# A change to a kernel

A Trainium2 kernel in raw Bass. Each change is traced through the code before it is run; then its result is given, and at the end why.

## The inputs

From the reference program:

~~~python
D_MODEL = 1024
BATCH = 1
SEQ = 256
DEPTH = 2
ROPE_THETA = 500000.0
NORM_EPS = 1e-6
LN_EPS = 1e-5
Q_BLOCK = 128
N_EVEN = (DEPTH + 1) // 2
N_ODD = DEPTH // 2
A_WIDTH = D_MODEL // 2
A_QK_DIM = 64
A_HEADS = A_WIDTH // (2 * A_QK_DIM)
A_V_DIM = 2 * A_QK_DIM
A_ROT = A_QK_DIM // 4
B_WIDTH = D_MODEL // 2
B_GROUPS = 4
B_GROUP_CH = B_WIDTH // B_GROUPS
B_CHUNK = 128
EVEN_IN = 3 * A_WIDTH + 2 * B_WIDTH
C_WIDTH = D_MODEL // 2
C_WINDOWS = (2, 4, 8, 16)
C_GROUPS = len(C_WINDOWS)
C_GROUP_CH = C_WIDTH // C_GROUPS
D_HEADS = 8
D_NOPE = 64
D_ROPE = 32
D_V = 64
D_Q_RANK = 384
D_KV_RANK = 256
D_WIDTH = D_HEADS * D_V
ODD_IN = C_WIDTH + D_Q_RANK + D_KV_RANK + D_ROPE
FFN_DENSE = 2816
N_EXPERTS = 8
TOP_K = 2
FFN_EXPERT = 3584
kernel_name = "hybrid_diffattn_sgu_pool_mla_moe"
~~~

The reference program's inputs, by name, type and shape:

~~~text
x: float32 [1, 256, 1024]
norm_mix_even: float32 [1, 1024]
w_in_even: float32 [1, 1024, 2560]
lam_q1: float32 [1, 64]
lam_k1: float32 [1, 64]
lam_q2: float32 [1, 64]
lam_k2: float32 [1, 64]
subln_g: float32 [1, 128]
sgu_ln_g: float32 [1, 512]
sgu_ln_b: float32 [1, 512]
sgu_w: float32 [1, 4, 128, 128]
sgu_b: float32 [1, 4, 128]
w_out_even: float32 [1, 1024, 1024]
norm_ffn_even: float32 [1, 1024]
ffn_wg: float32 [1, 1024, 2816]
ffn_wu: float32 [1, 1024, 2816]
ffn_wd: float32 [1, 2816, 1024]
norm_mix_odd: float32 [1, 1024]
w_in_odd: float32 [1, 1024, 1184]
pool_w: float32 [1, 4, 128, 128]
pool_scale: float32 [1, 512]
q_norm_g: float32 [1, 384]
w_uq: float32 [1, 384, 768]
kv_norm_g: float32 [1, 256]
w_ukv: float32 [1, 256, 1024]
w_out_odd: float32 [1, 1024, 1024]
norm_ffn_odd: float32 [1, 1024]
router: float32 [1, 1024, 8]
moe_wg: float32 [1, 8, 1024, 3584]
moe_wu: float32 [1, 8, 1024, 3584]
moe_wd: float32 [1, 8, 3584, 1024]
final_norm: float32 [1024]
~~~

## The kernel

This version passes the check below. Parts that the changes do not touch are left out, as marked.

~~~python
import math
from contextlib import ExitStack
import numpy as np
import concourse.bass as bass
from concourse import mybir
F32 = mybir.dt.float32
F32R = mybir.dt.float32r
I32 = mybir.dt.int32
ALU = mybir.AluOpType
ACT = mybir.ActivationFunctionType
AX = mybir.AxisListType
P = 128
D = 1024
S = 256
T = S // P
KC = D // P
NORM_EPS = 1e-6
LN_EPS = 1e-5
MAPS = 8
A_HEADS, A_QK, A_HALF = 4, 64, 8
D_QK, D_NOPE, D_HALF, D_V = 96, 64, 16, 64
A_SCALE = A_QK ** -0.5
D_SCALE = D_QK ** -0.5
# ... lines 24 to 40 left out
def constants():
# ... lines 42 to 60 left out
    bands = np.concatenate([band[:P], band[P:, :, P:]], axis=2)
    return table, np.ascontiguousarray(bands)
# ... lines 63 to 70 left out
def trunk(nc, A, consts_d, bands_d, out):
# ... lines 72 to 117 left out
    quanta = [(u, k) for u, unit in enumerate(units) for k in range(unit.quanta)]
    RING1, RING2, NQ = 4, 7, 4
    ORDER = []
    for f in range(FB):
        ORDER += [("gate", f), ("up", f)]
        if f:
            ORDER.append(("down", f - 1))
    ORDER.append(("down", FB - 1))
    UI = len(ORDER)
    QI = 4 * UI
    AHEAD = 2 * NQ
    assert UI % RING2 == 0 and QI % NQ == 0 and U1 % RING1 == 0
    pos_of = {o: n for n, o in enumerate(ORDER)}
# ... lines 131 to 137 stand in the diff
    for name, k in (("norm_mix_even", KC), ("norm_ffn_even", KC), ("norm_mix_odd", KC), ("norm_ffn_odd", KC),
                    ("q_norm_g", 3), ("kv_norm_g", 2), ("subln_g", 1)):
        GCOLS[name] = n
        n += k
    NG = n
    def first(name, i=0):
        return units[groups[name][i]].first
    def end(name, i=0):
        return units[groups[name][i]].first + units[groups[name][i]].quanta
    with ExitStack() as ctx:
        def sbuf(name, shape, dt=F32, on=ctx):
            return on.enter_context(nc.sbuf_tensor(name, [P] + list(shape), dt))
        def sem(name):
# ... lines 151 to 165 left out
        xt_hi = sbuf("xt_hi", [KC, S], F32R, on=turned)
        xt_lo = sbuf("xt_lo", [KC, S], F32R, on=turned)
# ... lines 168 to 181 left out
        qT = sbuf("qT", [MAPS, S], on=even)
        kT = sbuf("kT", [MAPS, S], on=even)
        e = sbuf("e", [MAPS, S], on=even)
        eT = sbuf("eT", [T, MAPS, P], on=even)
# ... lines 186 to 203 left out
        proj2 = sbuf("proj2", [T, 1184], on=odd)
        qT2 = sbuf("qT2", [MAPS, S], on=odd)
        kT2 = sbuf("kT2", [MAPS, S], on=odd)
        e2 = sbuf("e2", [MAPS, S], on=odd)
        eT2 = sbuf("eT2", [T, MAPS, P], on=odd)
        qf = sbuf("qf", [T, MAPS, D_QK], on=odd)
        kv = sbuf("kv", [T, MAPS, 2 * D_NOPE], on=odd)
        pool_w = sbuf("pool_w_sb", [4, P], on=odd)
        pool_s = sbuf("pool_s", [4], on=odd)
# ... lines 213 to 230 left out
        taken = [0]
        def small(*shape):
            a = taken[0]
            taken[0] += math.prod(shape)
            flat_part = xn[:, 1, a:taken[0]]
            if len(shape) == 2:
                return flat_part.rearrange("p (a b) -> p a b", a=shape[0])
            return flat_part.rearrange("p (a b c) -> p a b c", a=shape[0], b=shape[1])
        lg, top, rank, sel, gate, gtmp, place = (small(T, NE) for _ in range(7))
        cmp1, cmp2 = small(T, NE, NE), small(T, NE, NE)
        over, wts = small(4, NE), small(T, 4)
        rows, valid, more = small(T, ITEMS), small(T, ITEMS), small(T, 15)
        e_first = xn[:, 0, :].rearrange("p (m k) -> p m k", m=MAPS)
        kf = xn[:, :, 0:768].rearrange("p t (m d) -> p t m d", m=MAPS)
        bands = eT2[:, :, :, :].rearrange("p t m q -> p (t m q)")[:, 0:4 * 384].rearrange("p (g s) -> p g s", g=4)
        pooledT = qf[:, :, :, :].rearrange("p t m d -> p (t m d)")[:, 0:4 * S].rearrange("p (g s) -> p g s", g=4)
        qf_junk = qf[:, :, :, :].rearrange("p t m d -> p t (m d)")
        ps = ctx.enter_context(nc.psum_tensor("ps", [P, 8, 512], F32))
        flat = ps[:, :, :].rearrange("p b n -> p (b n)")
        xs = nc.dram_tensor("xs", (ITEMS + 1, P, D), F32, kind="Internal").ap()
        def st(name, k=0, n=None):
            at, w = dict(SSQ=(0, 8), MS=(8, 8), ROOT=(16, 8), NEGMAX=(24, 8), ESUM=(32, 8), MAX=(40, 8), EINV=(48, 8),
                         SUM=(56, 2), NEGMU=(58, 2), VSQ=(60, 2), LDOT=(62, 2), LEXP=(64, 2), NLAM=(66, 1), TMP=(67, 1),
                         JUNK=(68, 1), MARK=(69, 1), LEFT=(70, 1), NEGMAX1=(72, 8), ESUM1=(80, 8),
                         EINV1=(88, 8), RSTD=(96, 2), LNBIAS=(98, 2), RSTDQK=(100, 4),
                         SUBC=(104, 1), TABLE=(105, 1))[name]
            return stats[:, at + k:at + k + (w if n is None else n)]
        def con(name):
            a, b = CONST[name]
            return table[:, a:b]
        ident = con("ident")
        def slot(s):
            return ring_a[:, s] if s < RING1 else ring_b[:, s - RING1]
        ident_in, const_in, x_in, lead_gain_in, grow_in, gain_in, even_in, bands_in, odd_in, rw_in = map(sem, (
            "ident_in", "const_in", "x_in", "lead_gain_in", "grow_in", "gain_in", "even_in", "bands_in", "odd_in", "rw_in"))
# ... lines 266 to 268 left out
        t_ready = [sem("t_ready0"), sem("t_ready1")]
        t_free = [sem("t_free0"), sem("t_free1")]
        t_head, evacuated, kv_first = map(sem, ("t_head", "evacuated", "kv_first"))
# ... lines 272 to 307 left out
        def filled(k):
            return t_ready[k % 2], k // 2 + 1
        def emptied(k):
            return t_free[k % 2], k // 2 + 1
        def fbank(k):
            return k % 2 if fills["mix_odd"] <= k < fills["mix_odd"] + 4 else 6 + k % 2
        EV = dict(q=1, k=2, vb=3, ub=4, v=5, cq=6, ckv=7, uq0=8, uq1=9, ukv0=10, ukv1=11, pool=12)
# ... lines 315 to 388 left out
        def _(pool):
            def gains(*parts):
                at = 0
                for v, w in parts:
                    pool.dma_start(gain[:, at:at + w], v.partition_broadcast(P)).then_inc(gain_in, 16)
                    at += w
# ... lines 395 to 401 left out
            pool.dma_start(rw[:, :, :], A["router"][0].rearrange("(c p) n -> p c n", p=P)).then_inc(rw_in, 16)
# ... lines 403 to 418 left out
            pool.dma_start(bands, bands_d).then_inc(bands_in, 16)
            pool.dma_start(pool_w[:, :, :], A["pool_w"][0].rearrange("g c d -> c g d")).then_inc(odd_in, 16)
            with nc.allow_non_contiguous_dma("512 words, once"):
                pool.dma_start(pool_s[:, :], A["pool_scale"][0].rearrange("(g d) -> d g", d=P)).then_inc(odd_in, 16)
# ... lines 423 to 450 left out
            def extras():
# ... lines 452 to 458 left out
                settle(g.tensor_tensor(one, over[:, 1, :].rearrange("p (u b) -> p u b", u=1).to_broadcast([P, EXTRA, NE]),
                                     nth, ALU.subtract))
# ... lines 461 to 472 left out
            def token_rows():
# ... lines 474 to 485 left out
                def larger(out_, x, y, n):
                    settle(g.tensor_tensor(d[:, :, 0:n], x, y, ALU.subtract))
# ... lines 488 to 499 left out
                settle(g.tensor_tensor(row_f[:, :, 0:1], row_f[:, :, 0:1], row_f[:, :, 1:2], ALU.subtract))
                g.tensor_scalar(row_of[:, :, :], row_f[:, :, :], -1.0, None, ALU.add).then_inc(rows_done, 1)
            def kept_gates():
                kept = NE - 1
                settle(g.memset(valid[:, :, kept:NE], 0.0))
                for n in range(2):
                    settle(g.tensor_tensor(valid[:, :, 0:kept], rows[:, :, 0:kept], row_f[:, :, n:n + 1].to_broadcast(
                        [P, T, kept]), ALU.subtract))
# ... lines 508 to 541 left out
        def _(act):
            split = [0]
            heads_made = [0]
            copy = nc.scalar.activation
# ... lines 546 to 550 left out
            def hi_upto(n):
                while split[0] < min(n, Q1):
                    q = split[0]
                    u, k = quanta[q]
                    w = units[u].quantum
                    if u == 0 and k < units[0].quanta - 1:
                        act.wait_ge(first_in[k], 16)
                    elif u == 0 or k == 0:
                        act.wait_ge(loaded[u % RING1], 16 * (u // RING1 + 1))
                    if q >= NQ:
                        act.wait_ge(q_used, q - NQ + 1)
                    copy(w_hi[:, q % NQ, 0:w], slot(u % RING1)[:, k * w:(k + 1) * w], ACT.Copy).then_inc(hi_done, 1)
                    split[0] += 1
            def norm_sums(srcs, junk):
                for c, src in enumerate(srcs):
                    copy(junk[c], src, ACT.Square, accum_out=st("SSQ", c, 1)).then_inc(ssq_done, 1)
            def half_sums(half, tiles=range(T), junk=xn):
                for t in tiles:
                    cols = slice(512 * half, 512 * half + 512)
                    copy(junk[:, t, cols], h[:, t, cols], ACT.Square,
                         accum_out=st("SSQ", 2 * half + t, 1)).then_inc(ssq_done, 1)
            def root(n, w, at=0):
                act.wait_ge(ms_done, n)
                copy(st("ROOT", at, w), st("MS", at, w), ACT.Sqrt).then_inc(root_done, 1)
            def head(name, f, dst, chunks=2, base=0, g=None, each=None):
# ... lines 576 to 579 left out
                if g is None:
                    ins = copy(dst[:, c0:c0 + chunks, :], src, ACT.Copy, scale=1.0 if each is None else each)
                else:
                    for c in range(chunks):
                        at = GCOLS[g] + 2 * f + c
                        ins = copy(dst[:, c0 + c, :], src[:, c, :], ACT.Copy, scale=gcol[:, at:at + 1])
                ins.then_inc(t_head, 1)
            def head_tile(name, t, each=1.0):
                k = fills[name] + t
                act.wait_ge(*filled(k))
                copy(xt_hi[:, 4:8, P * t:P * (t + 1)], ps[:, 6 + k % 2, :].rearrange("p (c s) -> p c s", c=4), ACT.Copy,
                     scale=each).then_inc(t_head, 1)
            def evac(k, dst, src):
                act.wait_ge(*filled(k))
                copy(dst, src, ACT.Copy).then_inc(t_free[k % 2], 1)
            def qk_even(name, f, to, w):
                k = fills[name] + f
                m = 2 * (f % 4)
                evac(k, to[0:w, m:m + 2, :], ps[0:w, 6 + k % 2, :].rearrange("p (m s) -> p m s", m=2))
            def exponentials(L, ee, qt, maps):
# ... lines 600 to 602 left out
                for m in maps:
                    ins = copy(mine[:, m, 0:w], mine[:, m, 0:w], ACT.Exp, bias=st(neg, m, 1), accum_out=st(total, m, 1))
                return ins
            act.wait_ge(ident_in, 16)
            copy(st("TABLE"), ident[:, 0:1], ACT.Copy)
            act.wait_ge(lead_gain_done, 1)
            for f in range(4):
                head("mix_even", f, xt_hi, g="norm_mix_even")
# ... lines 611 to 617 left out
            for t in range(T):
                ins = copy(proj[:, t, 0:512], ps[:, t, :], ACT.Copy, scale=st("RSTD", t, 1))
            ins.then_inc(evacuated, 1)
            hi_upto(end("k") + 2)
            k = fills["sgu_w"]
            evac(k, sgu_wT[:, :, :], ps[:, 6 + k % 2, :].rearrange("p (g q) -> p g q", g=4))
            hi_upto(end("k") + 3)
            act.wait_ge(q_used, end("k"))
            for t in range(T):
                ins = copy(proj[:, t, 512:1024], ps[:, 2 + t, :], ACT.Copy, scale=st("RSTD", t, 1))
            ins.then_inc(evacuated, 1)
# ... lines 629 to 634 left out
            for t in range(T):
                ins = copy(proj[:, t, 2048:2560], ps[:, t, :], ACT.Gelu_apprx_tanh, scale=st("RSTD", t, 1),
                           accum_out=st("SUM", t, 1))
            ins.then_inc(evacuated, 1)
            act.wait_ge(mu_done, 1)
            for t in range(T):
                copy(e[:, 2 * t:2 * t + 2, :], proj[:, t, 2048:2560].rearrange("p (a s) -> p a s", a=2),
# ... lines 642 to 646 left out
            copy(st("LEXP"), st("LDOT"), ACT.Exp).then_inc(lam_exp, 1)
# ... lines 648 to 652 left out
            for t in range(T):
                ins = copy(proj[:, t, 1536:2048], ps[:, 2 + t, :], ACT.Gelu_apprx_tanh, scale=st("RSTD", t, 1))
            ins.then_inc(evacuated, 1)
# ... lines 656 to 659 left out
            evac(k, eT[:, 0, 4:8, :], ps[:, 6 + k % 2, :].rearrange("p (m s) -> p m s", m=4))
# ... lines 661 to 667 left out
            for t in range(T):
                ins = copy(proj[:, t, 1024:1536], ps[:, t, :], ACT.Copy, scale=st("RSTD", t, 1))
            ins.then_inc(evacuated, 1)
# ... lines 671 to 673 left out
            evac(k, eT[:, 1, 0:4, :], ps[:, 6 + k % 2, :].rearrange("p (m s) -> p m s", m=4))
# ... lines 675 to 685 left out
            for f in range(2):
                head("ffn", f, xt_hi, g="norm_ffn_even")
# ... lines 688 to 691 left out
            for f in range(2, 4):
                head("ffn", f, xt_hi, g="norm_ffn_even")
            root(5, 2)
            for f, w in enumerate(widths):
# ... lines 696 to 700 left out
                copy(x, x, ACT.Silu).then_inc(fsilu, 1)
# ... lines 702 to 705 left out
                copy(f_hi[:, f % 2, 0:c, :], x, ACT.Copy).then_inc(f_head, 1)
# ... lines 707 to 709 left out
            for f in range(2):
                head("mix_odd", f, xt_hi, g="norm_mix_odd")
# ... lines 712 to 716 left out
            for f in range(2, 4):
                head("mix_odd", f, xt_hi, g="norm_mix_odd")
# ... lines 719 to 722 left out
            for t in range(T):
                ins = copy(proj2[:, t, 512:512 + CQ], ps[:, 2 + t, 0:CQ], ACT.Copy, scale=st("RSTD", t, 1))
            ins.then_inc(evacuated, 1)
            act.wait_ge(evacuated, EV["cq"])
            norm_sums([proj2[:, t, 512:512 + CQ] for t in range(T)], [qf_junk[:, t, 0:CQ] for t in range(T)])
# ... lines 728 to 732 left out
            for t in range(T):
                ins = copy(proj2[:, t, 896:1184], ps[:, 4 + t, 0:288], ACT.Copy, scale=st("RSTD", t, 1))
            ins.then_inc(evacuated, 1)
            act.wait_ge(evacuated, EV["ckv"])
            for t in range(T):
                copy(qf_junk[:, t, 0:CKV], proj2[:, t, 896:896 + CKV], ACT.Square,
# ... lines 739 to 746 left out
            for t in range(T):
                copy(qf[:, t, :, :].rearrange("p m d -> p (m d)"), flat[:, 1024 * t:1024 * t + 768], ACT.Copy,
                     scale=st("RSTDQK", t, 1)).then_inc(evacuated, 1)
            hi_upto(first("ukv") + 4)
            for t in range(T):
                act.wait_ge(*((kv_first, 1) if t == 0 else (q_used, end("ukv"))))
                src = flat[:, 2048 * (1 - t):2048 * (1 - t) + 1024].rearrange("p (m d) -> p m d", m=MAPS)
                copy(kf[:, t, :, 0:D_NOPE], src[:, :, 0:D_NOPE], ACT.Copy, scale=st("RSTDQK", 2 + t, 1))
                copy(kv[:, t, :, D_NOPE:2 * D_NOPE], src[:, :, D_NOPE:2 * D_NOPE], ACT.Copy,
                     scale=st("RSTDQK", 2 + t, 1)).then_inc(evacuated, 1)
            b = first("pool")
            hi_upto(b + 4)
            qk_even("qk_d", 0, qT2, D_QK)
            qk_even("qk_d", 2, qT2, D_QK)
            hi_upto(b + 5)
            act.wait_ge(xs_cleared, 16)
            qk_even("qk_d", 4, kT2, D_QK)
# ... lines 764 to 785 stand in the diff
            exponentials(1, e2, 1, range(4, 8)).then_inc(exped, 1)
            for f in range(0, 4, 2):
                k = fills["p1_d"] + f
                evac(k, eT2[:, f // 2, 4 * (f % 2):4 * (f % 2) + 4, :],
                     ps[:, 6 + k % 2, :].rearrange("p (m s) -> p m s", m=4))
            hi_upto(b + 7)
            head_tile("od", 0)
            hi_upto(b + 8)
            head_tile("od", 1)
            hi_upto(end("oo_att", 0) + 3)
            copy(st("TABLE"), ident[:, 0:1], ACT.Sqrt)
            act.wait_ge(h_done, 3)
            half_sums(0)
            hi_upto(Q1)
            evac(fills["router"], xT[:, 0:2, :], ps[:, 6 + fills["router"] % 2, :].rearrange("p (c s) -> p c s", c=2))
            act.wait_ge(h_done, 4)
            half_sums(1, (0,))
            k = fills["router"] + 2
            evac(k, xT[:, 4:6, :], ps[:, 6 + k % 2, :].rearrange("p (c s) -> p c s", c=2))
# ... lines 805 to 807 left out
            copy(wts[:, :, 1:2], wts[:, :, 0:1], ACT.Exp).then_inc(top_exp, 1)
            assert split[0] == Q1
            def expert_head(i, q):
# ... lines 811 to 815 left out
                nc.scalar.activation(w_hi[:, (Q1 + q) % NQ, 0:1024], slot(j % RING2)[:, 1024 * k:1024 * k + 1024],
                                     ACT.Copy).then_inc(hi_done, 1)
            def gathered_heads(n):
                act.wait_ge(gathered, 2 * (n + 1))
                nc.scalar.activation(xg_hi[:, :, :], ps[:, 0:2, :].rearrange("p b (c s) -> p (b c) s", s=P),
                                     ACT.Copy).then_inc(xg_head, 2)
            def first_heads(b):
                act.wait_ge(gathered, b + 1)
                nc.scalar.activation(xg_hi[:, 4 * b:4 * b + 4, :], ps[:, b, :].rearrange("p (c s) -> p c s", s=P),
                                     ACT.Copy).then_inc(xg_head, 1)
            def y_rows(i, half):
# ... lines 827 to 829 left out
                nc.scalar.activation(y_kept[:, 512 * half:512 * half + 512], ps[:, 4 + half, :],
                                     ACT.Copy).then_inc(y_out, 1)
            def y_heads(i):
                for n in range(PIECES):
# ... lines 834 to 837 left out
                    nc.scalar.activation(y_rows_out[:, piece_cols[n]], piece_of_y[n], ACT.Copy).then_inc(y_copied, 1)
            def item_heads(i, start, by_product):
# ... lines 840 to 846 left out
                def hT_heads(f):
                    act.wait_ge(hT_ready, FB * i + f + 1)
                    nc.scalar.activation(hT_hi[:, f % 2], ps[:, 7, :].rearrange("p (c s) -> p c s", c=4),
                                         ACT.Copy).then_inc(hT_head, 1)
                for f in range(FB):
# ... lines 852 to 854 left out
                    if by_product and f == 1:
                        act.wait_ge(pickT_ready, i - NE + 2)
                        nc.scalar.activation(pickT[:, :], ps[:, 6, 0:S], ACT.Copy).then_inc(pickT_done, 1)
# ... lines 858 to 877 left out
            copy(st("MARK"), ident[:, 0:1], ACT.Copy).then_inc(y_out, 1)
# ... lines 879 to 890 left out
            copy(st("TABLE"), ident[:, 0:1], ACT.Sqrt)
            y_heads(extra_count + NE - 1)
            for n in range(PIECES):
                for t in range(T):
                    act.wait_ge(last_added, T * n + t + 1)
                    copy(tokens[:, t, piece_cols[n]], h[:, t, piece_cols[n]], ACT.Square,
# ... lines 897 to 900 left out
            copy(xn[:, 1, :], xn[:, 1, :], ACT.Copy, scale=st("ROOT", 1, 1)).then_inc(out_ready1, 1)
        @block.vector
        def _(dve):
# ... lines 904 to 910 left out
            def lo_upto(n):
                while split[0] < min(n, Q1):
# ... lines 913 to 916 left out
                    v.tensor_tensor(w_lo[:, q % NQ, 0:w], slot(u % RING1)[:, k * w:(k + 1) * w],
                                    w_hi[:, q % NQ, 0:w].bitcast(F32), ALU.subtract).then_inc(lo_done, 1)
# ... lines 919 to 937 left out
            def rest(name, f, dst, chunks=2, base=0, g=None, each=None):
                k = fills[name] + f
                heads_seen[0] += 1
                dve.wait_ge(t_head, heads_seen[0])
                src = ps[:, fbank(k), 0:256 * chunks].rearrange("p (c s) -> p c s", c=chunks)
                hi, lo = (d[:, base + 2 * f:base + 2 * f + chunks, :] for d in dst)
                if g is not None:
                    for c in range(chunks):
                        at = GCOLS[g] + 2 * f + c
                        ins = v.scalar_tensor_tensor(out=lo[:, c, :], in0=src[:, c, :], scalar=gcol[:, at:at + 1],
                                                     in1=hi[:, c, :].bitcast(F32), op0=ALU.mult, op1=ALU.subtract)
                elif each is not None:
                    ins = v.scalar_tensor_tensor(out=lo, in0=src, scalar=each, in1=hi.bitcast(F32), op0=ALU.mult,
                                                 op1=ALU.subtract)
                else:
                    ins = v.tensor_tensor(lo, src, hi.bitcast(F32), ALU.subtract)
                ins.then_inc(t_free[k % 2], 1)
            def rest_tile(name, t, each=None):
                k = fills[name] + t
                heads_seen[0] += 1
                dve.wait_ge(t_head, heads_seen[0])
                src = ps[:, 6 + k % 2, :].rearrange("p (c s) -> p c s", c=4)
                hi, lo = (d[:, 4:8, P * t:P * (t + 1)] for d in (xt_hi, xt_lo))
                if each is None:
                    ins = v.tensor_tensor(lo, src, hi.bitcast(F32), ALU.subtract)
                else:
                    ins = v.scalar_tensor_tensor(out=lo, in0=src, scalar=each, in1=hi.bitcast(F32), op0=ALU.mult,
                                                 op1=ALU.subtract)
                ins.then_inc(t_free[k % 2], 1)
            def rope(x, tab, half, G, tmp):
# ... lines 968 to 975 left out
                v.tensor_tensor(x1, tmp[0], tmp[1], ALU.subtract)
# ... lines 977 to 981 left out
            def evac(k, dst, src):
                dve.wait_ge(*filled(k))
                v.tensor_copy(dst, src).then_inc(t_free[k % 2], 1)
            def qk_odd(name, f, to, w):
                k = fills[name] + f
                m = 2 * (f % 4)
                evac(k, to[0:w, m:m + 2, :], ps[0:w, 6 + k % 2, :].rearrange("p (m s) -> p m s", m=2))
            causal = con("causal").rearrange("p (u k) -> p u k", u=1).to_broadcast([P, MAPS, P])
            def scores0(L, scale, bank):
                dve.wait_ge(scored, 3 * L + 1)
                v.scalar_tensor_tensor(out=e_first, in0=ps[:, bank:bank + 2, :].rearrange("p b (m k) -> p (b m) k", k=P),
                                       scalar=scale, in1=causal, op0=ALU.mult, op1=ALU.add).then_inc(sc_read, 1)
# ... lines 994 to 996 left out
            def scores1(L, ee, scale, bank, half):
                dve.wait_ge(scored, 3 * L + 2 + half)
                sc = ps[:, bank:bank + 2, :].rearrange("p b (m k) -> p (b m) k", k=S)
                mine = ee[:, 4 * half:4 * half + 4, :]
                v.tensor_scalar(mine[:, :, 0:P], sc[:, :, 0:P], scale, None, ALU.mult)
                v.scalar_tensor_tensor(out=mine[:, :, P:S], in0=sc[:, :, P:S], scalar=scale, in1=causal[:, 0:4, :],
                                       op0=ALU.mult, op1=ALU.add).then_inc(sc_read, 1)
                dve.wait_ge(sc_read, 3 * L + 2 + half)
                ins = v.reduce_max(st("MAX", 4 * half, 4), mine, AX.X)
                if half:
                    link(ins)
                    v.tensor_scalar(st("NEGMAX1"), st("MAX"), -1.0, None, ALU.mult).then_inc(negmax, 1)
# ... lines 1009 to 1019 left out
            def wide(name, at, n, u):
                return st(name, at, n).rearrange("p (m u) -> p m u", u=1).to_broadcast([P, n, u])
            def residual(half, done, banks, scale=False):
                dve.wait_ge(q_used, done)
                for t in range(T):
                    hb = h[:, t, 512 * half:512 * half + 512]
                    src = ps[:, banks[t] + half * (banks[2]), :]
                    if scale:
# ... lines 1028 to 1031 left out
                ins.then_inc(down_added if scale else h_done, 1)
# ... lines 1033 to 1035 left out
            for f in range(4):
                rest("mix_even", f, (xt_hi, xt_lo), g="norm_mix_even")
# ... lines 1038 to 1042 left out
            at = GCOLS["subln_g"]
            v.tensor_scalar(st("SUBC"), gcol[:, at:at + 1], 1.0 - LAM_INIT, None, ALU.mult).then_inc(gains_done, 1)
# ... lines 1045 to 1047 left out
            for n in range(2):
                ins = v.tensor_tensor_reduce(out=lamj[:, n, :], in0=lamv[:, 2 * n, :], in1=lamv[:, 2 * n + 1, :], scale=1.0,
# ... lines 1050 to 1053 left out
            for b, name in enumerate(("q", "k")):
                lo_upto(end(name) + 4)
                dve.wait_ge(evacuated, EV[name])
# ... lines 1057 to 1063 left out
            dve.wait_ge(evacuated, EV["vb"])
# ... lines 1065 to 1073 left out
            scores1(0, e, A_SCALE, 4, 0)
            lo_upto(b + 6)
            scores1(0, e, A_SCALE, 4, 1)
            lo_upto(b + 7)
            dve.wait_ge(lam_exp, 1)
            link(v.tensor_tensor(st("NLAM"), st("LEXP", 1, 1), st("LEXP", 0, 1), ALU.subtract))
            link(v.tensor_scalar(st("NLAM"), st("NLAM"), LAM_INIT, None, ALU.subtract))
            combine(e_first, 0)
            lo_upto(end("ub") + 4)
            dve.wait_ge(evacuated, EV["ub"])
            for f in range(2):
                k = fills["mixed"] + f
                dve.wait_ge(*filled(k))
                for gr in range(4):
                    ub = proj[:, f, 1536 + P * gr:1536 + P * (gr + 1)]
                    ins = v.scalar_tensor_tensor(out=ub, in0=ps[:, 6 + k % 2, P * gr:P * (gr + 1)],
                                                 scalar=sgu_b[:, gr:gr + 1], in1=ub, op0=ALU.add, op1=ALU.mult)
                ins.then_inc(t_free[k % 2], 1)
# ... lines 1092 to 1099 left out
            evac(k, eT[:, 0, 0:4, :], ps[:, 6 + k % 2, :].rearrange("p (m s) -> p m s", m=4))
# ... lines 1101 to 1129 left out
            for f in range(2):
                rest("ffn", f, (xt_hi, xt_lo), g="norm_ffn_even")
            residual(1, end("oe_att", 1), (2, 0, 1))
            lo_upto(end("oe_att", 1) + 5)
            for f in range(2, 4):
                rest("ffn", f, (xt_hi, xt_lo), g="norm_ffn_even")
# ... lines 1136 to 1143 left out
            v.tensor_copy(rrow[:, :], ps[:, 6 + k % 2, 0:S]).then_inc(t_free[k % 2], 1)
            row = rrow[:, :].rearrange("p (u s) -> p u s", u=1)
            for f, w in enumerate(widths):
# ... lines 1147 to 1152 left out
                if f == 0:
                    dve.wait_ge(*emptied(fills["rrow"]))
# ... lines 1155 to 1161 left out
                v.tensor_tensor(f_lo[:, f % 2, 0:c, :], x, f_hi[:, f % 2, 0:c, :].bitcast(F32),
                                ALU.subtract).then_inc(f_done, 1)
            b = first("down", LAST)
            lo_upto(b + 4)
            residual(0, b + 1, (4, 6, 1), scale=True)
            for f in range(2):
                rest("mix_odd", f, (xt_hi, xt_lo), g="norm_mix_odd")
            lo_upto(b + 5)
            residual(1, b + 2, (4, 6, 1), scale=True)
            lo_upto(b + 7)
            for f in range(2, 4):
                rest("mix_odd", f, (xt_hi, xt_lo), g="norm_mix_odd")
# ... lines 1174 to 1184 left out
            kpe = proj2[:, :, 1152:1184].rearrange("p t (u k) -> p t u k", u=1)
            link(rope(kpe, "ropeD", D_HALF, 1, [e2[:, 4 + n, 0:T * D_HALF].rearrange("p (t u k) -> p t u k", t=T, u=1)
                                                for n in range(4)]))
            v.tensor_copy(kf[:, :, :, D_NOPE:D_QK], kpe.to_broadcast([P, T, MAPS, 2 * D_HALF])).then_inc(kpe_done, 1)
            inverse(4, "RSTDQK").then_inc(rstd_done, 1)
            lo_upto(first("uq") + 5)
            rest("ckv", 0, (c_hi, c_lo), base=3, g="kv_norm_g")
            lo_upto(first("ukv") + 4)
            dve.wait_ge(evacuated, EV["uq1"])
            rope(qf[:, :, :, D_NOPE:D_QK], "ropeD", D_HALF, MAPS, scratch(e2, MAPS, D_HALF)).then_inc(roped, 1)
            b = first("pool")
            lo_upto(b + 4)
            qk_odd("qk_d", 1, qT2, D_QK)
            qk_odd("qk_d", 3, qT2, D_QK)
            lo_upto(b + 5)
            dve.wait_ge(xs_cleared, 16)
            qk_odd("qk_d", 5, kT2, D_QK)
            lo_upto(b + 6)
            qk_odd("qk_d", 7, kT2, D_QK)
# ... lines 1204 to 1222 stand in the diff
                v.tensor_tensor(proj2[:, qt, 0:512].rearrange("p (m d) -> p m d", m=MAPS),
                                ps[:, qt, :].rearrange("p (m d) -> p m d", m=MAPS),
                                wide(("EINV", "EINV1")[qt], 0, MAPS, D_V), ALU.mult).then_inc(od_done, 1)
            lo_upto(b + 4)
            values_out(0)
            lo_upto(b + 5)
            dve.wait_ge(exped, 4)
            link(v.reciprocal(st("EINV1"), st("ESUM1")))
            for f in range(1, 4, 2):
                k = fills["p1_d"] + f
                evac(k, eT2[:, f // 2, 4 * (f % 2):4 * (f % 2) + 4, :],
                     ps[:, 6 + k % 2, :].rearrange("p (m s) -> p m s", m=4))
            lo_upto(b + 7)
            values_out(1)
            rest_tile("od", 0)
            lo_upto(b + 8)
            rest_tile("od", 1)
# ... lines 1240 to 1244 left out
            k = fills["router"] + 1
            evac(k, xT[:, 2:4, :], ps[:, 6 + k % 2, :].rearrange("p (c s) -> p c s", c=2))
            residual(1, end("oo_att", 1), (4, 2, 1))
            k = fills["router"] + 3
            evac(k, xT[:, 6:8, :], ps[:, 6 + k % 2, :].rearrange("p (c s) -> p c s", c=2))
# ... lines 1250 to 1262 left out
            link(v.tensor_tensor(wts[:, :, 0:1], top[:, :, 1:2], top[:, :, 0:1], ALU.subtract))
# ... lines 1264 to 1285 left out
            k = fills["prefix"]
# ... lines 1287 to 1297 left out
            def expert_rest(i, q):
                j, k = q // 4, q % 4
                dve.wait_ge(hi_done, Q1 + QI * i + q + 1)
                v.tensor_tensor(w_lo[:, (Q1 + q) % NQ, 0:1024], slot(j % RING2)[:, 1024 * k:1024 * k + 1024],
                                w_hi[:, (Q1 + q) % NQ, 0:1024].bitcast(F32), ALU.subtract).then_inc(lo_done, 1)
# ... lines 1303 to 1306 left out
            def gathered_rests(n):
                dve.wait_ge(xg_head, 2 * (n + 1))
                v.tensor_tensor(xg_lo[:, :, :], ps[:, 0:2, :].rearrange("p b (c s) -> p (b c) s", s=P),
                                xg_hi[:, :, :].bitcast(F32), ALU.subtract).then_inc(xg_rest, 2)
            def first_rests(b):
                dve.wait_ge(xg_head, b + 1)
                v.tensor_tensor(xg_lo[:, 4 * b:4 * b + 4, :], ps[:, b, :].rearrange("p (c s) -> p c s", s=P),
                                xg_hi[:, 4 * b:4 * b + 4, :].bitcast(F32), ALU.subtract).then_inc(xg_rest, 1)
# ... lines 1315 to 1330 left out
            def item_rests(i, start, by_product, kept=False):
# ... lines 1332 to 1338 left out
                def hT_rests(f):
                    dve.wait_ge(hT_head, FB * i + f + 1)
                    v.tensor_tensor(hT_lo[:, f % 2], ps[:, 7, :].rearrange("p (c s) -> p c s", c=4),
                                    hT_hi[:, f % 2].bitcast(F32), ALU.subtract).then_inc(hT_rest, 1)
# ... lines 1343 to 1397 left out
        def _(pe):
            def bank_free(k):
                if k >= 2:
                    pe.wait_ge(*emptied(k - 2))
# ... lines 1402 to 1405 left out
            def turn(name, f, src, chunks=2):
                k = fills[name] + f
                bank_free(k)
# ... lines 1409 to 1411 left out
                ins.then_inc(t_ready[k % 2], 1)
# ... lines 1413 to 1417 left out
            def turn_qk(name, f, w, src):
                k = fills[name] + f
                bank_free(k)
# ... lines 1421 to 1424 left out
                ins.then_inc(t_ready[k % 2], 1)
            def turn_probs(name, f, src):
                k = fills[name] + f
                bank_free(k)
                for m in range(4):
                    ins = pe.transpose(ps[:, 6 + k % 2, P * m:P * (m + 1)], src(m), ident)
                ins.then_inc(t_ready[k % 2], 1)
            def projection(q, kq, w, banks, tiles=range(T)):
                for t in tiles:
                    for c in range(2):
                        kc = 2 * kq + c
                        ins = three(ps[:, banks[t], 0:w], xt_hi[:, kc, P * t:P * (t + 1)], xt_lo[:, kc, P * t:P * (t + 1)],
                                    q % NQ, c * w, (c + 1) * w, kc == 0, kc == KC - 1)
                return ins
            def scores_first(qt_, kt_, w, bank):
                for m in range(MAPS):
# ... lines 1441 to 1454 left out
            def attention_tile(q, kq, half, banks, t):
                for c in range(2):
                    kc = 4 + 2 * kq + c
                    ins = three(ps[:, banks[t] + half, :], xt_hi[:, kc, P * t:P * (t + 1)],
                                xt_lo[:, kc, P * t:P * (t + 1)], q % NQ, 512 * c, 512 * c + 512, False, kc == KC - 1)
                return ins
            def attention_first(name, fill, banks):
                q = first(name, 0)
                pe.wait_ge(lo_done, q + 1)
                pe.wait_ge(*emptied(fill))
# ... lines 1465 to 1467 left out
                pe.wait_ge(*emptied(fill + 1))
# ... lines 1469 to 1475 left out
            def turn_tile(name, t, src):
                k = fills[name] + t
                bank_free(k)
                for c in range(4):
                    ins = pe.transpose(ps[:, 6 + k % 2, P * c:P * (c + 1)], src(c), ident)
                ins.then_inc(t_ready[k % 2], 1)
# ... lines 1482 to 1492 left out
            for kq in range(4):
                q = first("q") + kq
                pe.wait_ge(lo_done, q + 1)
                pe.wait_ge(*emptied(fills["mix_even"] + kq))
# ... lines 1497 to 1500 left out
            for kq in range(4):
# ... lines 1502 to 1504 left out
                if kq == 0:
                    k = fills["sgu_w"]
                    bank_free(k)
                    pe.wait_ge(sgu_masked, 1)
                    for gr in range(4):
                        ins = pe.transpose(ps[:, 6 + k % 2, P * gr:P * (gr + 1)], sgu_w[:, gr, :], ident)
                    ins.then_inc(t_ready[k % 2], 1)
            pe.wait_ge(evacuated, EV["q"])
# ... lines 1513 to 1523 left out
            pe.wait_ge(evacuated, EV["k"])
            for kq in range(4):
# ... lines 1526 to 1528 left out
                if kq == 0:
                    pe.wait_ge(*emptied(fills["qk_a"] + 6))
                    pe.wait_ge(*emptied(fills["qk_a"] + 7))
# ... lines 1532 to 1536 left out
                else:
                    pe.wait_ge(*emptied(fills["sgu_w"]))
                    pe.wait_ge(ln_applied, 2)
                    for f in range(2):
                        k = fills["mixed"] + f
                        bank_free(k)
                        for gr in range(4):
                            ins = pe.matmul(ps[:, 6 + k % 2, P * gr:P * (gr + 1)], sgu_wT[:, gr, :],
                                            proj[:, f, 2048 + P * gr:2048 + P * (gr + 1)], start=True, stop=True)
                        ins.then_inc(t_ready[k % 2], 1)
            pe.wait_ge(evacuated, EV["vb"])
            for kq in range(4):
# ... lines 1549 to 1554 left out
                elif kq == 2:
                    pe.wait_ge(*emptied(fills["mixed"] + 1))
                    pe.wait_ge(*emptied(fills["mixed"]))
# ... lines 1558 to 1560 left out
            pe.wait_ge(evacuated, EV["ub"])
            pe.wait_ge(*emptied(fills["ob"]))
            pe.wait_ge(*emptied(fills["ob"] + 1))
            for c in range(4):
                q = first("oe_mix") + c
                pe.wait_ge(lo_done, q + 1)
                if c == 0:
# ... lines 1568 to 1570 left out
                    pe.wait_ge(evacuated, EV["v"])
# ... lines 1572 to 1577 left out
                if c == 0:
                    pe.wait_ge(*emptied(fills["p0_a"]))
# ... lines 1580 to 1587 left out
                elif c == 1:
                    pe.wait_ge(*emptied(fills["p1_a"]))
                    pe.wait_ge(*emptied(fills["p1_a"] + 1))
# ... lines 1591 to 1606 left out
            def ffn_up(f, name):
# ... lines 1608 to 1610 left out
                for kq in range(unit.quanta):
# ... lines 1612 to 1614 left out
                    for n, fc in enumerate((0, 2, 1, 3) if opening else range(w // P)):
                        if opening and kq == 0 and n == 2:
                            pe.wait_ge(h_done, 2)
                        for c in range(per):
                            kc = kq * per + c
                            if opening and n == 0 and c % 2 == 0:
                                pe.wait_ge(*emptied(fills["ffn"] + kc // 2))
                            o = ps[:, base + fc, 256 * part:256 * part + 256]
                            a, b = c * w + P * fc, c * w + P * (fc + 1)
                            pe.matmul(o, w_hi[:, q % NQ, a:b], xt_hi[:, kc, :], start=(kc == 0), stop=False)
                            pe.matmul(o, w_hi[:, q % NQ, a:b], xt_lo[:, kc, :], start=False, stop=False)
                            ins = pe.matmul(o, w_lo[:, q % NQ, a:b], xt_hi[:, kc, :], start=False, stop=(kc == KC - 1))
# ... lines 1627 to 1630 left out
                    if opening and kq == 2:
                        k = fills["rrow"]
                        bank_free(k)
# ... lines 1634 to 1638 left out
                        ins.then_inc(t_ready[k % 2], 1)
# ... lines 1640 to 1658 left out
            for name, f in FORDER:
                if name == "gate" and f == 1:
                    pe.wait_ge(*emptied(fills["ffn"] + 3))
                    pe.wait_ge(*emptied(fills["rrow"]))
# ... lines 1663 to 1671 left out
            for name, w, banks in (("cq", CQ, (2, 3)), ("ckv", 1184 - CKV0, (4, 5))):
                for kq in range(4):
                    q = first(name) + kq
                    pe.wait_ge(lo_done, q + 1)
                    if name == "cq":
                        pe.wait_ge(*emptied(fills["mix_odd"] + kq))
# ... lines 1678 to 1682 left out
                    elif kq == 0:
                        pe.wait_ge(evacuated, EV["cq"])
                        turn("cq", 0, lambda c, t: proj2[:, t, 512 + P * c:512 + P * (c + 1)])
                        turn("cq", 1, lambda c, t: proj2[:, t, 512 + P * c:512 + P * (c + 1)], chunks=1)
            pe.wait_ge(*emptied(fills["mix_odd"] + 2))
            pe.wait_ge(*emptied(fills["mix_odd"] + 3))
            for c in range(3):
                q = first("uq") + c
                pe.wait_ge(lo_done, q + 1)
                if c == 0:
                    pe.wait_ge(*emptied(fills["cq"]))
                    pe.wait_ge(evacuated, EV["cq"])
                elif c == 2:
                    pe.wait_ge(*emptied(fills["cq"] + 1))
# ... lines 1697 to 1701 left out
                if c == 0:
                    pe.wait_ge(evacuated, EV["ckv"])
                    turn("ckv", 0, lambda c, t: proj2[:, t, 896 + P * c:896 + P * (c + 1)])
            pe.wait_ge(*emptied(fills["ckv"]))
            for t in range(T):
                pe.wait_ge(evacuated, EV["uq0"] if t else EV["ckv"])
# ... lines 1708 to 1721 left out
            pe.wait_ge(evacuated, EV["uq1"])
            for kq in range(4):
                q = first("pool") + kq
                pe.wait_ge(lo_done, q + 1)
                for t in range(T):
# ... lines 1727 to 1735 left out
                    elif (kq, t) == (1, 0):
                        turn_q(3)
                        pe.wait_ge(kpe_done, 1)
                        pe.wait_ge(evacuated, EV["ukv1"])
                        turn_k(4)
                    elif (kq, t) == (1, 1):
                        turn_k(5)
                        turn_k(6)
                    elif (kq, t) == (2, 0):
                        turn_k(7)
                    elif (kq, t) == (2, 1):
                        pe.wait_ge(*emptied(fills["qk_d"] + 6))
                        pe.wait_ge(*emptied(fills["qk_d"] + 7))
                        scores_first(qT2, kT2, D_QK, 0)
# ... lines 1750 to 1774 stand in the diff
            for m in range(MAPS):
                ins = pe.matmul(ps[:, 0, D_V * m:D_V * (m + 1)], eT2[:, 0, m, :], kv[:, 0, m, D_NOPE:D_NOPE + D_V], start=True,
                                stop=True)
            ins.then_inc(o_ready, 1)
            odd_out = (4, 2)
            pe.wait_ge(evacuated, EV["ukv0"])
# ... lines 1781 to 1787 stand in the diff
                    for f in range(4):
                        turn_probs("p1_d", f, lambda m: e2[:, 4 * (f % 2) + m, P * (f // 2):P * (f // 2 + 1)])
                elif c == 2:
                    for f in range(4):
                        pe.wait_ge(*emptied(fills["p1_d"] + f))
                    for m in range(MAPS):
                        for kt in range(T):
                            ins = pe.matmul(ps[:, 1, D_V * m:D_V * (m + 1)], eT2[:, kt, m, :],
                                            kv[:, kt, m, D_NOPE:D_NOPE + D_V], start=(kt == 0), stop=(kt == T - 1))
                    ins.then_inc(o_ready, 1)
                    pe.wait_ge(od_done, 1)
                    turn_tile("od", 0, lambda c: proj2[:, 0, P * c:P * (c + 1)])
            pe.wait_ge(od_done, 2)
            turn_tile("od", 1, lambda c: proj2[:, 1, P * c:P * (c + 1)])
            attention_first("oo_att", fills["od"], odd_out)
            attention_second("oo_att", 0, odd_out)
            pe.wait_ge(h_done, 3)
            for f in range(2):
                turn("router", f, h_chunk)
# ... lines 1807 to 1814 left out
            pe.wait_ge(*emptied(fills["router"]))
            pe.wait_ge(*emptied(fills["router"] + 1))
            logits(0, 4)
            pe.wait_ge(h_done, 4)
            for f in range(2, 4):
                turn("router", f, h_chunk)
            keep_pace(2, 5, 256)
            pe.wait_ge(*emptied(fills["router"] + 2))
            pe.wait_ge(*emptied(fills["router"] + 3))
            logits(4, KC).then_inc(logits_done, 1)
            keep_pace(5, 5, 256)
            k = fills["prefix"]
# ... lines 1827 to 1833 left out
            pe.matmul(o[:, 2 * NE:3 * NE], ones, sel[:, 1, :], start=False, stop=True).then_inc(t_ready[k % 2], 1)
# ... lines 1835 to 1948 left out
INS = ["x", "norm_mix_even", "w_in_even", "lam_q1", "lam_k1", "lam_q2", "lam_k2", "subln_g", "sgu_ln_g", "sgu_ln_b",
       "sgu_w", "sgu_b", "w_out_even", "norm_ffn_even", "ffn_wg", "ffn_wu", "ffn_wd", "norm_mix_odd", "w_in_odd",
       "pool_w", "pool_scale", "q_norm_g", "w_uq", "kv_norm_g", "w_ukv", "w_out_odd", "norm_ffn_odd", "router",
       "moe_wg", "moe_wu", "moe_wd", "final_norm"]
def kernel(**inputs):
# ... lines 1954 to 1958 left out
    arrays["consts"], arrays["bands"] = constants()
# ... lines 1960 to 1962 left out
    trunk(nc, {n: aps[f"in_{n}"] for n in INS}, aps["consts"], aps["bands"], out)
    r = run(nc, [arrays], core_ids=[0])
    return r.results[0]["out_0"]
~~~

## The check

Each version is built for the chip and then run in the instruction-level simulator with its race detector on. The run must end, and the outputs must be finite and agree with the reference within bounds. A version can fail by a data race, a semaphore race, a deadlock, NaN or inf, wrong values, a read of memory that it has not written, or a refusal by the build. The simulator fills memory that was never written with NaN and refuses most reads of bytes that still belong to an earlier tile.

## Change 1, to the kernel above

~~~diff
--- before.py
+++ after.py
@@ -131,7 +131,7 @@
     fills, n = {}, 0
     for name, k in (("mix_even", 4), ("sgu_w", 1), ("qk_a", 8), ("mixed", 2), ("p0_a", 1), ("ob", 2),
                     ("p1_a", 2), ("oa", 2), ("ffn", 4), ("rrow", 1), ("mix_odd", 4), ("cq", 2), ("ckv", 1), ("qk_d", 8),
-                    ("pooled", 4), ("p0_d", 2), ("poolout", 4), ("p1_d", 4), ("od", 2), ("router", 4), ("prefix", 1)):
+                    ("p0_d", 2), ("pooled", 2), ("poolout", 2), ("p1_d", 4), ("od", 2), ("router", 4), ("prefix", 1)):
         fills[name] = n
         n += k
     GCOLS, n = {}, 0
@@ -764,22 +764,25 @@
             qk_even("qk_d", 6, kT2, D_QK)
             hi_upto(b + 7)
             exponentials(1, e2, 0, range(8)).then_inc(exped, 1)
-            hi_upto(b + 8)
             act.wait_ge(q_used, end("pool"))
             for t in range(T):
                 ins = copy(proj2[:, t, 0:512], ps[:, 2 + t, :], ACT.Copy, scale=st("RSTD", t, 1))
             ins.then_inc(evacuated, 1)
-            for f in range(4):
+            for f in range(2):
+                k = fills["p0_d"] + f
+                evac(k, eT2[:, 0, 4 * f:4 * f + 4, :], ps[:, 6 + k % 2, :].rearrange("p (m s) -> p m s", m=4))
+            hi_upto(b + 8)
+            for f in range(2):
                 k = fills["pooled"] + f
-                evac(k, pooledT[:, f, :], ps[:, 6 + k % 2, 0:256])
-            k = fills["p0_d"]
-            evac(k, eT2[:, 0, 0:4, :], ps[:, 6 + k % 2, :].rearrange("p (m s) -> p m s", m=4))
-            for f in range(4):
+                evac(k, pooledT[:, 2 * f:2 * f + 2, :], ps[:, 6 + k % 2, :].rearrange("p (g s) -> p g s", g=2))
+            act.wait_ge(odd_in, 32)
+            for f in range(2):
                 k = fills["poolout"] + f
                 act.wait_ge(*filled(k))
-                if f == 0:
-                    act.wait_ge(odd_in, 32)
-                copy(xt_hi[:, f, :], ps[:, 6 + k % 2, 0:256], ACT.Copy, scale=pool_s[:, f:f + 1]).then_inc(t_head, 1)
+                for n in range(2):
+                    gr = 2 * f + n
+                    ins = copy(xt_hi[:, gr, :], ps[:, 6 + k % 2, 256 * n:256 * (n + 1)], ACT.Copy, scale=pool_s[:, gr:gr + 1])
+                ins.then_inc(t_head, 1)
             exponentials(1, e2, 1, range(4))
             b = first("oo_mix")
             hi_upto(b + 5)
@@ -1204,19 +1207,20 @@
             lo_upto(b + 7)
             scores0(1, D_SCALE, 0)
             scores1(1, e2, D_SCALE, 0, 0)
+            scores1(1, e2, D_SCALE, 0, 1)
             lo_upto(b + 8)
-            scores1(1, e2, D_SCALE, 0, 1)
             dve.wait_ge(exped, 3)
             link(v.reciprocal(st("EINV"), st("ESUM")))
-            k = fills["p0_d"] + 1
-            evac(k, eT2[:, 0, 4:8, :], ps[:, 6 + k % 2, :].rearrange("p (m s) -> p m s", m=4))
-            for f in range(4):
+            for f in range(2):
                 k = fills["poolout"] + f
                 heads_seen[0] += 1
                 dve.wait_ge(t_head, heads_seen[0])
-                v.scalar_tensor_tensor(out=xt_lo[:, f, :], in0=ps[:, 6 + k % 2, 0:256], scalar=pool_s[:, f:f + 1],
-                                       in1=xt_hi[:, f, :].bitcast(F32), op0=ALU.mult,
-                                       op1=ALU.subtract).then_inc(t_free[k % 2], 1)
+                for n in range(2):
+                    gr = 2 * f + n
+                    ins = v.scalar_tensor_tensor(out=xt_lo[:, gr, :], in0=ps[:, 6 + k % 2, 256 * n:256 * (n + 1)],
+                                                 scalar=pool_s[:, gr:gr + 1], in1=xt_hi[:, gr, :].bitcast(F32), op0=ALU.mult,
+                                                 op1=ALU.subtract)
+                ins.then_inc(t_free[k % 2], 1)
             b = first("oo_mix")
             def values_out(qt):
                 dve.wait_ge(o_ready, 3 + qt)
@@ -1750,25 +1754,30 @@
                     else:
                         pe.wait_ge(sc_read, 4 + t)
                         scores_second(qT2, kT2, D_QK, 0, t)
-            pe.wait_ge(evacuated, EV["pool"])
-            pe.wait_ge(bands_in, 16)
-            for gr in range(4):
-                k = fills["pooled"] + gr
-                bank_free(k)
-                pe.matmul(ps[:, 6 + k % 2, 0:256], proj2[:, 0, P * gr:P * (gr + 1)], bands[:, gr, 0:256], start=True, stop=False)
-                ins = pe.matmul(ps[:, 6 + k % 2, P:256], proj2[:, 1, P * gr:P * (gr + 1)], bands[:, gr, 256:384], start=False,
-                                stop=True)
-                ins.then_inc(t_ready[k % 2], 1)
             pe.wait_ge(exped, 3)
             for f in range(2):
                 turn_probs("p0_d", f, lambda m: e_first[:, 4 * f + m, 0:P])
+            pe.wait_ge(evacuated, EV["pool"])
+            pe.wait_ge(bands_in, 16)
+            for f in range(2):
+                k = fills["pooled"] + f
+                bank_free(k)
+                for n in range(2):
+                    gr, at = 2 * f + n, 256 * n
+                    pe.matmul(ps[:, 6 + k % 2, at:at + 256], proj2[:, 0, P * gr:P * (gr + 1)], bands[:, gr, 0:256], start=True,
+                              stop=False)
+                    ins = pe.matmul(ps[:, 6 + k % 2, at + P:at + 256], proj2[:, 1, P * gr:P * (gr + 1)], bands[:, gr, 256:384],
+                                    start=False, stop=True)
+                ins.then_inc(t_ready[k % 2], 1)
             pe.wait_ge(odd_in, 32)
-            for gr in range(4):
-                k = fills["poolout"] + gr
-                bank_free(k)
-                pe.wait_ge(*emptied(fills["pooled"] + gr))
-                pe.matmul(ps[:, 6 + k % 2, 0:256], pool_w[:, gr, :], pooledT[:, gr, :], start=True, stop=True).then_inc(
-                    t_ready[k % 2], 1)
+            for f in range(2):
+                k = fills["poolout"] + f
+                pe.wait_ge(*emptied(fills["pooled"] + f))
+                for n in range(2):
+                    gr = 2 * f + n
+                    ins = pe.matmul(ps[:, 6 + k % 2, 256 * n:256 * (n + 1)], pool_w[:, gr, :], pooledT[:, gr, :], start=True,
+                                    stop=True)
+                ins.then_inc(t_ready[k % 2], 1)
             pe.wait_ge(*emptied(fills["p0_d"]))
             pe.wait_ge(*emptied(fills["p0_d"] + 1))
             pe.wait_ge(sc_read, 6)
@@ -1781,7 +1790,8 @@
             for c in range(4):
                 q = first("oo_mix") + c
                 pe.wait_ge(lo_done, q + 1)
-                pe.wait_ge(*emptied(fills["poolout"] + c))
+                if c % 2 == 0:
+                    pe.wait_ge(*emptied(fills["poolout"] + c // 2))
                 mix_rows(q, c, xt_hi, xt_lo, odd_out, c == 0)
                 if c == 1:
                     pe.wait_ge(exped, 4)
~~~

### Trace

1. The diff, in order.
- `fills`: p0_d moves ahead of pooled; pooled and poolout shrink from 4 fills to 2.
- ACT: both p0_d evacuations into `eT2[:, 0, ...]` now come right after the `proj2` copies. `hi_upto(b + 8)` follows them. The pooled evacuations take two groups each into `pooledT`. The poolout heads take two groups each into `xt_hi`, with one `t_head` per pair.
- DVE: `scores1(..., 1)` moves ahead of `lo_upto(b + 8)`. The p0_d second-half evacuation is gone, and the poolout rests go in pairs.
- PE first hunk: p0_d transposes come before pooled; pooled and poolout put two groups in a bank.
- PE second hunk: the poolout wait is on `c // 2`, only for even c.

2. Fill numbers. mix_even 0–3, sgu_w 4, qk_a 5–12, mixed 13–14, p0_a 15, ob 16–17, p1_a 18–19, oa 20–21, ffn 22–25, rrow 26, mix_odd 27–30, cq 31–32, ckv 33, qk_d 34–41. New: p0_d 42–43, pooled 44–45, poolout 46–47, p1_d 48–51, od 52–53, router 54–57, prefix 58. The old numbers were p1_d 52, od 56, router 58, prefix 62, so every later start drops by 4. The parity and bank 6 + k % 2 therefore stay the same, and `filled`/`emptied` recompute from k. Each fill still produces one `t_ready` and one `t_free`: 42 and 43 from ACT, 44 and 45 from ACT, 46 and 47 from DVE. Counts agree.

3. Can poolout overwrite a bank too early, having no `bank_free`? For f=0, k=46 and `bank_free` would wait for 44; the code waits `emptied(fills["pooled"] + 0)`, which is 44. For f=1 it is 45 against k=47. That wait also covers the data in `pooledT`. Closed by that line.

4. Two groups in one bank with `start=True`. Pooled f=0: gr 0 writes columns 0:256 with start, then adds into 128:256; gr 1 writes 256:512 with start, then adds into 384:512. The Trainium skill's PSUM page says a `first_mm` matmul clears written-bits over the whole 2 KiB bank but keeps the data. Group 0 takes no further accumulation once gr 1 starts, so its sums survive. Poolout uses start and stop in one matmul for each half. Closed.

5. `t_head` counts. ACT makes one increment per f, on the second copy; DVE adds one to `heads_seen` per f and waits for it. Both fall from 4 to 2 together, so the later `head_tile`/`rest_tile` pairs stay aligned. ACT executes its copies in queue order and the increment is on the last. Consistent.

6. Does ACT or PE block on the new order? ACT waits `q_used` at `end("pool")`, copies `proj2`, then waits `filled(42)`. PE issues the p0_d transposes after `exped` 3, which ACT raised before `proj2`. `bank_free(42)` needs 40, and 43 needs 41, both already waited for in the passing score section. PE then waits `evacuated` 12, raised before ACT's p0_d evacuation. DVE's `scores1` half 1 needs `scored` 6, which PE reaches before this point. `hi_upto(b + 8)` takes quanta up to b+7, needing `q_used` b+4, already passed by ACT. No cycle shows.

7. What lives in the target of the p0_d evacuation? `eT2` is [T, MAPS, P], 2048 words per partition. The unchanged line is `bands = eT2[:, :, :, :].rearrange("p t m q -> p (t m q)")[:, 0:4 * 384]`. So `bands` is words 0:1536 of `eT2`, and group gr is words 384·gr to 384·gr+384. It is filled by `pool.dma_start(bands, bands_d).then_inc(bands_in, 16)` and read by the pooled matmuls as `bands[:, gr, 0:256]` and `bands[:, gr, 256:384]`.

8. In the old order, all pooled matmuls came before the p0_d transposes on PE, and ACT evacuated pooled before p0_d. The overwrite of `bands` was thereby ordered after its last read. Does anything keep this in the new order? ACT's `evac(k, eT2[:, 0, 4 * f:4 * f + 4, :], ...)` writes words 0:512 for f=0 and 512:1024 for f=1. Its only new wait is `filled(42)` and `filled(43)`, that is `t_ready` from the transposes, which PE now issues before the pooled matmuls. So the write is not held behind the reads.

9. Trip f=0 of pooled, k=44: `bank_free(44)` waits `emptied(42)`, which is `t_free[0]` ≥ 22. That orders PE after ACT's first evacuation only. gr 0 reads words 0:384, now holding probabilities, and gr 1 reads words 384:768. ACT's second evacuation writes 512:1024 and signals `t_free[1]`, which PE does not wait for until f=1 (`bank_free(45)`). So PE reading words 512:768 through `bands[:, 1, ...]` and ACT writing them have no ordering in either direction. `evacuated` 12 precedes both evacuations and does not help. That is an unordered write and read of SBUF on two engines.

10. The bands DMA as well. PE's `pe.wait_ge(bands_in, 16)` now stands after the transposes, and the printed ACT lines before the evacuation have no wait on `bands_in`. The old pooled wait carried that ordering to ACT. ACT's write of words 0:1024 and the DMA's write of 0:1536 appear unordered as well; the lines around the DMA's issue are partly left out, so only the PE/ACT pair is taken as settled.

11. Even with a lucky schedule, pooled f=0 reads group 0 from overwritten words, so the pooling branch would be wrong: finite attention probabilities in place of the band matrix.

12. Remaining places. The `pooledT` slices [P, 2, 256] match the PSUM view g=2, s=256. In oo_mix, c=0 waits for poolout 46 (groups 0,1) and c=2 for 47, which covers groups 2,3. No new operand touches a forbidden memory.

13. Weighing: the pooled f=0 read of words 512:768 against ACT's evacuation of fill 43 is unordered on every schedule, and the detector sees it before final values are compared. Wrong pooled values are certain as well but would show only at the comparison. The forecast is a data race on the bytes shared by `bands` and `eT2`.

Verdict before the run: it fails with a data race (chance of passing: 3 in 100).

### Result

The version failed with a data race.

~~~text
RaceCondition: Single-core race (core 0)
READ(eT2) without proper synchronization with prior op WRITE(eT2) which is Activation instruction #250, but this READ is only synchronized with Activation instructions through #249.
Prior Instruction I-1278 : ACT Activation wait:S[t_ready1]>=22 out=[dt.float32@eT2_set+512:[[2048, 128], [1, 512]]] in=[dt.float32@ps_set+3584:[[4096, 128], [1, 512]], 0, 1, 0] func=ActivationFunctionType.Copy  update:S[t_free1]++1
Current Instruction I-6637 :  PE Matmult out=[dt.float32@ps_set+3328:[[4096, 128], [1, 256]]] in=[dt.float32@eT2_set+384:[[2048, 128], [1, 256]], dt.float32@proj2_set+128:[[2368, 128], [1, 128]]] start_tensor_calc=True stop_tensor_calc=False tile_size=(128, 128) tile_position=(0, 0) 
~~~

## Trying a fix

Steps 8 and 9 found this. ACT I-1278, fill 43's evacuation, writes `eT2` words 512:1024; PE I-6637 reads words 384:640 as `bands[:, 1, 0:256]`. Activation #250 is unwaited. The 1536-word `bands` and the first tile's probabilities cannot coexist in `eT2`, so pooled must precede p0_d.

~~~diff
--- before.py
+++ after.py
@@ -132,5 +132,5 @@
     for name, k in (("mix_even", 4), ("sgu_w", 1), ("qk_a", 8), ("mixed", 2), ("p0_a", 1), ("ob", 2),
                     ("p1_a", 2), ("oa", 2), ("ffn", 4), ("rrow", 1), ("mix_odd", 4), ("cq", 2), ("ckv", 1), ("qk_d", 8),
-                    ("p0_d", 2), ("pooled", 2), ("poolout", 2), ("p1_d", 4), ("od", 2), ("router", 4), ("prefix", 1)):
+                    ("pooled", 2), ("p0_d", 2), ("poolout", 2), ("p1_d", 4), ("od", 2), ("router", 4), ("prefix", 1)):
         fills[name] = n
         n += k
@@ -770,10 +770,10 @@
             ins.then_inc(evacuated, 1)
             for f in range(2):
+                k = fills["pooled"] + f
+                evac(k, pooledT[:, 2 * f:2 * f + 2, :], ps[:, 6 + k % 2, :].rearrange("p (g s) -> p g s", g=2))
+            hi_upto(b + 8)
+            for f in range(2):
                 k = fills["p0_d"] + f
                 evac(k, eT2[:, 0, 4 * f:4 * f + 4, :], ps[:, 6 + k % 2, :].rearrange("p (m s) -> p m s", m=4))
-            hi_upto(b + 8)
-            for f in range(2):
-                k = fills["pooled"] + f
-                evac(k, pooledT[:, 2 * f:2 * f + 2, :], ps[:, 6 + k % 2, :].rearrange("p (g s) -> p g s", g=2))
             act.wait_ge(odd_in, 32)
             for f in range(2):
@@ -1755,7 +1755,4 @@
                         pe.wait_ge(sc_read, 4 + t)
                         scores_second(qT2, kT2, D_QK, 0, t)
-            pe.wait_ge(exped, 3)
-            for f in range(2):
-                turn_probs("p0_d", f, lambda m: e_first[:, 4 * f + m, 0:P])
             pe.wait_ge(evacuated, EV["pool"])
             pe.wait_ge(bands_in, 16)
@@ -1770,7 +1767,11 @@
                                     start=False, stop=True)
                 ins.then_inc(t_ready[k % 2], 1)
+            pe.wait_ge(exped, 3)
+            for f in range(2):
+                turn_probs("p0_d", f, lambda m: e_first[:, 4 * f + m, 0:P])
             pe.wait_ge(odd_in, 32)
             for f in range(2):
                 k = fills["poolout"] + f
+                bank_free(k)
                 pe.wait_ge(*emptied(fills["pooled"] + f))
                 for n in range(2):
~~~

Pooled takes fills 42–43, p0_d 44–45 and poolout still 46–47. ACT writes `eT2` only after `filled(44)`, whose transposes follow every `bands` read and the `bands_in` wait. The reorder makes poolout's pooled wait too weak for its banks, so `bank_free(k)` supplies 44 and 45. PE and ACT keep the same fill order, and no cycle shows. The paired groups keep finished sums. Left-out users of these banks remain a small risk. Chance of passing: 90 in 100.

The patched version passed the check.

The run confirms that pooled before p0_d, with two groups a bank, passes; the patched version was not run on a chip. It cures the fault, and `bank_free(k)` supplies fills 44 and 45. It gives up the early p0_d transposes.

"so pooled must precede p0_d" is too strong: that holds only while the evacuation targets `eT2`. Putting the probabilities in `qT2`, whose score matmuls precede the transposes on PE, is another place to try; left-out lines may use `qT2`.

## Why change 1 failed

The rule, from the message: a read must be synchronized with the earlier write. The Trainium skill's overview calls unsynchronized access a real hazard between independent engines. In the passing kernel the pooled matmuls preceded the transposes on PE, so `t_ready` carried that order to both evacuations.

A chip would be harmed: with the `bands` DMA landed first, fill 42's evacuation has overwritten words 0:512 before group 0 reads 0:384.

The trace in hindsight. The forecast was right, by the true cause. Step 9 decided it, resting on the overlay in step 7 and the lost order in step 8.

Surer than the printed lines allow: step 9's "now holding probabilities", step 11, "Even with a lucky schedule, pooled f=0 reads group 0 from overwritten words", and step 13's "certain as well". Step 10 does not settle the order of the `bands` DMA and the evacuation; were the DMA to land later, `bands` would be intact and the first-tile probabilities lost instead. Wrong values hold in both cases; wrong pooled values are certain only if the DMA landed first, which the printed lines do not settle.

Step 10's DMA pair rests on left-out lines, and no run shows it. The patched version orders that pair too: PE passes `pe.wait_ge(bands_in, 16)` before the pooled matmuls and the transposes, whose `t_ready` releases the evacuations.

To carry over. When transposes or matmuls are reordered on PE, look up every view that shares the evacuation's target tensor, and check that the last read of the overlaid data still comes before the fill whose semaphore releases the overwrite, or that another wait holds the overwrite behind that read.
